# A change to a kernel

A Trainium2 kernel in raw Bass. Each change is traced through the code before it is run; then its result is given, and at the end why.

## The inputs

From the reference program:

~~~python
D_MODEL = 1024
BATCH = 1
SEQ = 256
DEPTH = 2
N_MEM = 256
EPS = 1e-6
NEG_INF = -1e30
Q_BLOCK = 128
DIFF_HEADS = 8
DIFF_QK_DIM = 64
DIFF_V_DIM = 2 * DIFF_QK_DIM
DIFF_QK_WIDTH = 2 * DIFF_HEADS * DIFF_QK_DIM
DIFF_WIDTH = DIFF_HEADS * DIFF_V_DIM
DIL_GROUPS = ((128, 1), (512, 4), (2048, 16))
N_DIL_GROUPS = len(DIL_GROUPS)
DIL_HEADS = 4
DIL_HEAD_DIM = 128
DIL_WIDTH = DIL_HEADS * DIL_HEAD_DIM
DIL_QKV_WIDTH = N_DIL_GROUPS * DIL_WIDTH
MEM_HEADS = 4
MEM_HEAD_DIM = 128
MEM_WIDTH = MEM_HEADS * MEM_HEAD_DIM
N_BRANCH = 3
REL_BUCKETS = 32
REL_MAX_DIST = 1024
N_BIAS_HEADS = DIFF_HEADS + N_DIL_GROUPS * DIL_HEADS
IN_SIZES = (DIFF_QK_WIDTH, DIFF_QK_WIDTH, DIFF_WIDTH, DIFF_WIDTH,
            DIL_QKV_WIDTH, DIL_QKV_WIDTH, DIL_QKV_WIDTH, DIL_WIDTH,
            MEM_WIDTH, MEM_WIDTH, N_BRANCH * D_MODEL)
N_IN = sum(IN_SIZES)
DEPTH_2 = 4
N_MIXERS = 3
HEAD_DIM = 64
RMS_EPS = 1e-6
SWA_Q_HEADS = D_MODEL // HEAD_DIM
SWA_KV_HEADS = SWA_Q_HEADS // 4
def setup_inputs(seed=0):
    out = dict(first_inputs(seed))
    for name, value in second_inputs(seed + 1).items():
        if name != "x":
            out[name + "_2"] = value
    return out
def setup_inputs(seed=0):
    import zlib
    import numpy as np
    out = dict(_drawn_inputs(seed))
    spreads = {}
    factors = {'g_norm': 3.313,
     'g_mem': 8.0,
     'swa_sinks_2': 8.0,
     'gla_b_gate_2': 5.036,
     'gla_head_norm_2': 5.271}
    for name, (base, spread) in spreads.items():
        noise = np.random.default_rng([zlib.crc32(name.encode()), seed]).standard_normal(out[name].shape)
        drawn = base * np.exp(spread * noise) if base else spread * noise
        out[name] = __import__('jax').numpy.asarray(drawn.astype(out[name].dtype))
    for name, factor in factors.items():
        out[name] = (out[name] * factor).astype(out[name].dtype)
    return out
~~~

## The kernel

This version passes the check below. Parts that the changes do not touch are left out, as marked.

~~~python
import math
from contextlib import ExitStack
import numpy as np
import concourse.bass as bass
from concourse import mybir
F32 = mybir.dt.float32
F32R = mybir.dt.float32r
ALU = mybir.AluOpType
ACT = mybir.ActivationFunctionType
AXX = mybir.AxisListType.X
P = 128
D = 1024
# ... lines 13 to 15 left out
EPS = 1e-6
# ... lines 17 to 20 left out
NSPL = 7
# ... lines 22 to 27 left out
    half, max_exact = 16, 8
# ... lines 29 to 46 left out
    inv = (1.0 / (np.float32(150000.0) ** (np.arange(0, 64, 2, dtype=np.float32) / np.float32(64)))
           ).astype(np.float32)
# ... lines 49 to 76 left out
    up = (j[:, None] <= j[None, :]).astype(np.float32)
# ... lines 78 to 88 left out
    def up(self, event, by=1):
        name = event[0]
        self.n[name] = self.n.get(name, 0) + by
        if self.real:
            assert self.value[event] == self.n[name], event
        else:
            assert event not in self.value, event
            self.value[event] = self.n[name]
        return self.handle(name), by
    def at(self, event):
        if self.real:
            return self.handle(event[0]), self.value[event]
        return self.handle(event[0]), 0
class Engine:
    def __init__(self, e):
        self.e, self.met = e, {}
    def wait_ge(self, sem, value):
        if self.e is not None and self.met.get(id(sem), 0) < value:
            self.met[id(sem)] = value
            self.e.wait_ge(sem, value)
    def then_inc(self, sem, by):
        return self
# ... lines 111 to 114 left out
    def activation(self, out, a, func, bias=0.0, scale=1.0, accum=None):
        return self.e.activation(out, a, func, bias=bias, scale=scale, accum_out=accum) if self.e else self
    def tensor_copy(self, out, a):
        return self.e.tensor_copy(out, a) if self.e else self
    def tensor_tensor(self, out, a, b, op):
        return self.e.tensor_tensor(out, a, b, op) if self.e else self
    def tensor_scalar(self, out, a, s1, s2, op0, op1=None):
        if not self.e:
            return self
        return self.e.tensor_scalar(out, a, s1, None, op0) if op1 is None else self.e.tensor_scalar(out, a, s1, s2, op0, op1)
    def scalar_tensor_tensor(self, out, a, s, b, op0, op1):
        return self.e.scalar_tensor_tensor(out=out, in0=a, scalar=s, in1=b, op0=op0, op1=op1) if self.e else self
    def tensor_reduce(self, out, a, op, negate=False):
        return self.e.tensor_reduce(out, a, AXX, op, negate=negate) if self.e else self
    def reciprocal(self, out, a):
        return self.e.reciprocal(out, a) if self.e else self
# ... lines 131 to 138 left out
        self.ps, self.S, self.W = ps, S, W
# ... lines 140 to 143 left out
        self.ps, self.S, self.W = s.ps[:, k, :], s.S[:, 520 * k:520 * k + 514], s.W[:, 768 * k:768 * k + 512]
# ... lines 145 to 147 left out
        self.hi, self.lo = hi, lo
        self.tok = [[[], []] for _ in range(8)]
        self.tok_hi = [[[], []] for _ in range(8)]
        self.free = [[] for _ in range(8)]
# ... lines 152 to 160 left out
class Sub:
    def __init__(self, A, b0):
        self.A, self.b0 = A, b0
        self.hi, self.lo = A.hi[:, b0:8, :], A.lo[:, b0:8, :]
    def write(self, b, n, toks, ts, hi):
        self.A.write(self.b0 + b, n, toks, ts, hi)
    def waits(self, b, n):
        return self.A.waits(self.b0 + b, n)
# ... lines 169 to 175 left out
        self.kind, self.n, self.name, self.s, self.kw = kind, n, name, 0, kw
# ... lines 177 to 184 left out
        self.i, self.r, self.ld, self.n, self.ada, self.ends, self.land = i, r, ld, n, ada, None, 0
class Memory:
    def __init__(self, nc, ctx, I, C, out):
        def sb(name, shape, dt=F32):
            return ctx.enter_context(nc.sbuf_tensor(name, shape, dt))
        self.I, self.C, self.out = I, C, out
# ... lines 191 to 193 left out
        self.X = sb("X", [P, 2, D])
# ... lines 195 to 208 left out
        self.sel = sb("sel", [P, 16], F32R)
        self.S = [sb(f"S{j}", [P, 1040]) for j in range(2)]
        self.W = [sb(f"W{j}", [P, 1536]) for j in range(2)]
# ... lines 212 to 218 stand in the diff
    res, at = [], 0
    for c0, n in segs:
        res.append((at, n, w[r0:r0 + nk * P, c0:c0 + n].rearrange("(c p) n -> p c n", p=P)))
        at += n
    return res
def unit_pieces(key, w, K, segs):
    return [("w", key, cseg(w, k * 256, 2, segs)) for k in range(K // 256)]
def layer1_pieces(I, l):
    wi = I["w_in"][l]
    res = []
    def add(key, w, K, segs):
        res.extend(unit_pieces(key, w, K, segs))
    def mkv(l):
        for u in range(2):
            add(("mkv", l, u), I["w_mem_kv"][l], D, [(u * 512, 512)])
    if l == 0:
        mkv(0)
        mkv(1)
    def g(o, gi):
        return (OFF[o] + gi * 512 + pr * 256, 256)
    pr = 0
    add(("dil", l, 0, 3), wi, D, [g("lv", 0), g("lv", 1)])
    add(("mq", l), wi, D, [(OFF["mq"], 512)])
    add(("mg", l), wi, D, [(OFF["mg"], 512)])
    for pr in range(2):
        add(("dil", l, pr, 0), wi, D, [g("lq", 0), g("lq", 1)])
        add(("dil", l, pr, 1), wi, D, [g("lq", 2), g("lk", 2)])
        add(("dil", l, pr, 2), wi, D, [g("lk", 0), g("lk", 1)])
        if pr:
            add(("dil", l, pr, 3), wi, D, [g("lv", 0), g("lv", 1)])
        add(("dil", l, pr, 4), wi, D, [g("lv", 2), (OFF["lg"] + pr * 256, 256)])
    for hf in range(2):
        for i in (2, 3, 1, 0):
            add(("diff", l, hf, i), wi, D, [(i * 1024 + hf * 512, 512)])
    for u in range(2):
        add(("gate", l, 2, u), wi, D, [(OFF["mgate"] + 2048 + u * 512, 512)])
        add(("ym", l, u), I["w_br_mem"][l], 512, [(u * 512, 512)])
    for u in range(2):
        add(("gate", l, 1, u), wi, D, [(OFF["mgate"] + 1024 + u * 512, 512)])
        add(("yb", l, u), I["w_br_dil"][l], 512, [(u * 512, 512)])
    for u in range(2):
        add(("gate", l, 0, u), wi, D, [(OFF["mgate"] + u * 512, 512)])
    for u in range(2):
        add(("ya", l, u), I["w_br_diff"][l], D, [(u * 512, 512)])
    for u in range(2):
        add(("wo", l, u), I["w_out"][l], D, [(u * 512, 512)])
    return res
def layer2_pieces(I, l):
    res = []
    def add(key, w, K, segs):
        res.extend(unit_pieces(key, w, K, segs))
    kind, j = l % 3, l // 3
    if kind == 0:
        for u in (2, 0, 1):
            add(("swa", l, u), I["swa_w_in_2"][j], D, [(u * 512, 512)])
        wo = I["swa_w_o_2"][j]
    elif kind == 1:
        for u in (2, 0, 1, 3, 4, 5):
            add(("gla", l, u), I["gla_w_in_2"][j], D, [(u * 512, 512)])
        wo = I["gla_w_o_2"][j]
    else:
        for u in (4, 0, 2, 1, 3, 5):
            add(("fox", l, u), I["fox_w_in_2"][j], D, [(u * 512, 512)])
        wo = I["fox_w_o_2"][j]
    for kh in range(2):
        for u in range(2):
            add(("wo2", l, u, kh), wo[kh * 512:kh * 512 + 512, :], 512, [(u * 512, 512)])
    for u in range(12):
        if u < 11:
            add(("gu", l, u), I["ffn_w_gu_2"][l], D, [(u * 256, 256), (DFF + u * 256, 256)])
        if u > 0:
            v = u - 1
            for w, kc in {8: [(8, 0)], 9: [(8, 1), (9, 0), (9, 1)]}.get(v, [(v, 0), (v, 1)]):
                res.append(("w", ("dn", l, w), [("dn", 0, I["ffn_w_down_2"][l][w * 256 + kc * P:w * 256 + kc * P + P, :])]))
    return res
def turning(key):
    name, last = key[0], key[-1]
# ... lines 296 to 298 left out
def spread(main, extra, skip, end):
    ok = [skip <= i < len(main) - end and not any(turning(m[1]) for m in main[max(0, i - 5):i + 2])
          and main[i][1][0] not in ("diff", "gate", "ym", "yb", "swa", "gla", "fox", "wo2") for i in range(len(main))]
    gave, seen = 0, 0
    res = []
    for i, m in enumerate(main):
        res.append(m)
        seen += ok[i]
        want = len(extra) * seen // max(1, sum(ok)) if ok[i] else 0
        while gave < want:
            res.append(extra[gave])
            gave += 1
    assert gave == len(extra)
    return res
def weight_stream(I):
# ... lines 314 to 323 stand in the diff
        self.M, self.e, self.at, self.up = M, Engine(eng), tally.at, tally.up
        self.HT, self.OT = TA(M.HTh, M.HTl), TA(M.OTh, M.OTl)
        self.slots = [Slot(M.AB[j], M.S[j], M.W[j]) for j in range(2)]
        for j, sl in enumerate(self.slots):
            sl.j = j
        self.gfree, self.gheld, self.gage = [[] for _ in range(4)], [False] * 4, [0] * 4
        self.pfree, self.pbusy = [[] for _ in range(NB)], [False] * NB
        self.smn, self.nid = 0, 0
        self.pend, self.live, self.place, self.age = [], [None] * 2, list(self.slots), 0
        self.stream = weight_stream(M.I)
        self.piece, self.half, self.halves, self.adaq, self.held, self.steps = 0, 0, [], [], 0, 0
# ... lines 335 to 341 stand in the diff
        self.later, self.rests, self.early, self.soon, self.seats = [], [], None, [], False
        self.seat, self.clk, self.loose = None, {"PE": 0, "DVE": 0, "ACT": 0}, []
        self.afree, self.aheld, self.bclk = [[] for _ in range(4)], [False] * 4, [0] * 8
    def h_none(self, *a):
        pass
    h_load = h_memset = h_piece = h_split = h_rest = h_ada = h_add = h_mod = h_mm = h_mm1 = h_none
# ... lines 348 to 354 stand in the diff
        return sem, self.nid
    def gbank(self):
        if self.seats:
# ... lines 358 to 363 left out
    def smc(self, n):
        if self.smn % SM + n > SM:
            self.smn += SM - self.smn % SM
        a = self.smn % SM
        self.smn += n
        return self.M.sm[:, a:a + n]
    def blk(self, n):
        return Blk(self, n)
    def mk_blk(self, n):
        def fits():
            return any(not any(self.pbusy[k:k + n]) for k in range(NB - n + 1)) and (
                self.pbusy.count(False) >= n + 2 or not self.busy())
        if self.seats and self.busy() and not fits():
            self.advance(lambda: fits() or not self.busy())
        return Blk(self, n)
    def busy(self):
        return bool(self.pend) or bool(self.loose) or any(x is not None for x in self.live)
    def spend(self, engine, us, ready=0):
# ... lines 382 to 407 left out
    def advance(self, done=None):
# ... lines 409 to 460 left out
        return Unit(kind, len(ops), name, ops=ops, ends=[begin], age=self.age, b={}, **kw)
    def heads(self, name, t, bias=False, **kw):
# ... lines 463 to 465 left out
        for kc in range(w):
# ... lines 467 to 520 left out
        self.soon = [x for x in self.soon if x[0] > 0]
# ... lines 522 to 528 left out
        kind, key, segs = self.stream[i]
# ... lines 530 to 554 left out
        p.ends = self.spend("ACT", 1.05, p.land)
# ... lines 556 to 559 left out
    def ada(self, p):
        l, u, k = p.ada
        if k == 0:
            self.acc = self.blk(2)
        done = ("ve_ada", p.ada)
        self.h_ada(self.M.raw[:, p.r], k, self.acc, p.ld, done)
        self.raw_free[p.r] = [done]
        self.freed[p.r] = self.spend("DVE", 1.5, p.land)
        if k == 3:
            self.adaq.append((l, u, self.acc, done, p.i))
# ... lines 570 to 577 left out
    def urgent(self):
        for k, (_, n, _) in enumerate(self.halves):
            p = [p for p in self.todo if p.ada is None and p.n == n]
            if p:
                if p[0].ends is None and p[0].land > self.clk["ACT"] + 0.3:
                    return
                made = p[0].ends if p[0].ends is not None else self.clk["ACT"] + 1.05
                if max(self.clk["DVE"], made) + 1.24 + 1.2 > self.clk["PE"] + 2.75 * k:
                    self.put(p[0])
    def filling(self):
        res = []
# ... lines 589 to 604 left out
    def take(self, key, ahead=True):
        if ahead:
            self.refill()
        elif not self.halves:
            self.refill(1)
        k, n, lo = self.halves.pop(0)
        assert k == key, (k, key)
        for p in [p for p in self.todo if p.ada is None and p.n == n]:
            self.put(p)
        self.held += 1
        self.steps += 1
        return n, lo
    def give(self, n, used):
# ... lines 618 to 665 stand in the diff
    def gemm(self, A, b0, key, K, modes, evac):
        if self.seats:
            self.advance(lambda: self.gheld.count(False) > (1 if key[0] == "gla" and key[2] == 5 else 2))
        gs, nk = [], K // P
        for _ in range(2):
# ... lines 671 to 708 left out
        done = self.new("ve_ev")
        self.spend("DVE", 0.7, self.spend("ACT", 0.62, self.clk["PE"]))
        self.h_silu(blk.a[:, g * 512:g * 512 + 512], ps[:, :], full, blk.w, self.new("ac_ev"), done)
        blk.tok = blk.tok + [done]
        return [done]
    def load(self, queue, name, dst, src, waits=()):
        ev = (name, "in")
        self.h_load(queue, ev, dst, src, waits)
        return ev
    def mean(self, t, N):
        q, done = self.smc(1), self.new("ve_n")
        self.h_mean(q, N.n4[:, 2 * t:2 * t + 1], N.n4[:, 2 * t + 1:2 * t + 2], N.sq[t], done)
        return q, done
    def rstd(self, q, have, r=None):
        r = self.smc(1) if r is None else r
        done = self.new("po_r")
        self.h_pow(q, r, have, done)
        return r, done
    def square(self, N, t, u, src, ready, tmp):
        done = self.new("ac_sq")
# ... lines 729 to 734 left out
        c, done = slice(u * 512, u * 512 + 512), self.new("ve_n")
        self.h_xa(N.row[t].a[:, c], src, N.A.a[:, c], ready, N.A.tok + N.row[t].w, done)
        N.row[t].tok = N.row[t].tok + [done]
    def row_gain(self, name, src, queue="POOL"):
        b = self.mk_blk(4)
        b.tok = [self.load(queue, name, b.a, src.unsqueeze(0).to_broadcast([P, D]), b.w)]
        return b
    def rstd_of(self, ss, n, mult, ready):
        ms, r = self.smc(n), self.smc(n)
        mean, done = self.new("ve_n"), self.new("po_r")
# ... lines 745 to 747 left out
        g, tr = self.gbank(), self.new("pe_tr")
        self.h_tr(g, src, ready, self.gfree[g], tr)
        return g, tr
    def affine(self, t, c, g, tr, scol, bcol, ctok, hn=False):
        tmp, have = self.mk_blk(2), self.new("ac_tr" if c else "ve_tr")
# ... lines 753 to 755 left out
    def split_tr(self, t, c, g, dst, tmp, have, const=1.0):
        hi, lo = self.new("ac_tr"), self.new("ve_tr")
        src = (self.M.GB[g][:, :] if tmp is None else tmp.a).rearrange("p (k q) -> p k q", k=4)
# ... lines 759 to 765 left out
    def to_T(self, src, ready, dst, scol=None, bcol=None, const=1.0, ctok=(), nk=8, hn=False):
# ... lines 767 to 779 left out
        part = make(0)
# ... lines 781 to 787 left out
        part = make(1)
# ... lines 789 to 798 left out
    def normed(self, N, factor=None):
# ... lines 800 to 829 left out
    def setup(self):
        M, I, C = self.M, self.M.I, self.M.C
# ... lines 832 to 840 left out
        rows = ((0, 8, I["c_2"].rearrange("l (a p) -> (l a) p", p=P)),
                (8, 10, I["gla_head_norm_2"].rearrange("l (a p) -> (l a) p", p=P)))
        for r0, r1, src in rows:
# ... lines 844 to 908 left out
        for r, _ in u["bias"]:
# ... lines 910 to 1057 left out
        done = [self.new("ve_n"), self.new("ve_n")]
# ... lines 1059 to 1063 left out
        M, I, memb, b0, d0, self.trmem = self.M, self.M.I, self.memb, self.mk_blk(8), [], []
# ... lines 1065 to 1077 left out
        self.xtok = [[self.tx], [self.tx]]
# ... lines 1079 to 1084 left out
        N, d1 = Norm(self, self.gn), [None, None]
# ... lines 1086 to 1110 left out
        part = [make(0), make(1)]
# ... lines 1112 to 1119 left out
    def layer1(self, l):
        M, I = self.M, self.M.I
        HT, OT, gemm = self.HT, self.OT, self.gemm
# ... lines 1123 to 1179 left out
        to, blocks = {"n": [0, 0]}, {"free": False}
# ... lines 1181 to 1197 left out
        mg = merged.a.rearrange("p (t d) -> p t d", t=2)
# ... lines 1199 to 1209 left out
        def y_of(key, b0, K, u, gb, first):
            last = []
            def ev(g, ps, full):
                gated = self.new("ve_ev")
# ... lines 1214 to 1217 left out
                added = None if first else self.new("ve_ev" if end else "po_ev")
# ... lines 1219 to 1227 left out
        for u in range(2):
            gb = gate_of(2, u)
# ... lines 1230 to 1232 left out
        for u in range(2):
            gb = gate_of(1, u)
# ... lines 1235 to 1240 left out
        N = Norm(self, self.row_gain("gn1", I["g_norm"][1]) if l == 0 else None)
# ... lines 1242 to 1248 left out
        def merge(t):
            self.refill(4 + t)
            self.rest()
            def part(c):
# ... lines 1253 to 1258 left out
        last = self.apart(HT, ("wo", l, 1), resid(1))
# ... lines 1260 to 1263 left out
        gb = self.row_gain("gf", I["g_final"])
        N2 = self.modulated(0, 0)
        xg, by_gain = [self.mk_blk(4) for _ in range(2)], [[], []]
# ... lines 1267 to 1274 left out
        def both_norms(t):
            m, have = self.mean(t, N)
            q, sums, total = self.smc(2), self.new("ve_n"), self.new("ve_n")
# ... lines 1278 to 1283 left out
        def make(t):
            part = then(t)
            r, tr = r1[t]
            for u in range(2):
                c, done = slice(u * 512, u * 512 + 512), self.new("ve_n")
                self.h_by(M.X[:, t, c], xg[t].a[:, c], r, [tr] + by_gain[t], done)
                self.xtok[t] = self.xtok[t] + [done]
            xg[t].release(self.xtok[t])
# ... lines 1292 to 1304 stand in the diff
        xs = self.M.X[:, t, u * 512:u * 512 + 512]
        if gb is None:
            self.h_addx(xs, ps, full, list(self.xtok[t]), added)
            read = added
        else:
            self.h_resid(xs, tmp, ps, gb.a[:, u * 512:u * 512 + 512], full, gb.tok, list(self.xtok[t]), read, added)
        N.nx[t].append(added)
        def sums():
# ... lines 1313 to 1321 left out
        M, j = self.M, l // 3
# ... lines 1323 to 1406 left out
        src = wb.a[:, 0:P].rearrange("p (c n) -> p c n", n=16)
        tl = self.load("POOL", name, src, w.rearrange("(c p) n -> p c n", p=P), wb.w)
        lo = self.new("ve_ev")
# ... lines 1410 to 1414 left out
        g, full = self.gbank(), self.new("pe_nar")
# ... lines 1416 to 1422 left out
        M, V, R, st = self.M, [self.glaV, None], [None, None], {"n": [0, 0]}
# ... lines 1424 to 1428 left out
        aT, wg, bgt, tmp = self.mk_blk(1), self.mk_blk(2), self.mk_blk(2), self.mk_blk(4)
        tw = self.load("POOL", "wgu", wg.a[0:16, :], M.I["gla_w_gate_up_2"][0], wg.w)
        tb = self.load("POOL", "bgt", bgt.a, M.I["gla_b_gate_2"].to_broadcast([P, 512]), bgt.w)
        g, full = self.narrow()
        F = {"g": g, "full": full, "aT": aT, "wg": wg, "tw": tw, "bgt": bgt, "tb": tb, "la": la, "tmp": tmp}
# ... lines 1434 to 1496 left out
        M, vb, st = self.M, [self.foxv, None], {"t": [], "n": [0, 0]}
# ... lines 1498 to 1501 left out
        g, full = self.narrow()
        F = {"g": g, "full": full, "zt": zt, "fb": fb, "tbf": tbf, "z8": z8, "cum": cb.a, "tcm": tcm}
# ... lines 1504 to 1519 left out
        done = []
# ... lines 1521 to 1554 left out
    def out_proj(self, l, end):
# ... lines 1556 to 1575 left out
        gb = self.mod_row(l, 16)
        N = self.modulated(l, 1)
        ws = {}
        def part(t, u, h, late=False):
# ... lines 1580 to 1599 left out
        last = ([part(0, u, h) for u in range(2) for h in range(2)], [part(1, 0, 0)],
                [part(1, 0, 1), part(1, 1, 0), part(1, 1, 1, True)])
        self.turn(last, self.normed(N), self.ffn_head(l))
    def ffn_head(self, l):
        act, made = self.mk_blk(2), []
        self.ffn0 = act, made
        def ev(t, ps, full):
            tmp = self.mk_blk(2)
            tanh, gated, u = self.new("ac_ev"), self.new("ve_ev"), self.new("ve_ev")
# ... lines 1609 to 1613 left out
    def ffn(self, l):
        M, OT = self.M, self.OT
        acc_free = self.slots[0].ps_free + self.slots[1].ps_free
        act, made = self.ffn0
# ... lines 1618 to 1635 left out
        for v in range(1, 11):
# ... lines 1637 to 1639 left out
            def ev(g, ps, full):
# ... lines 1641 to 1645 left out
                self.h_gu(1, ps[:, :], full, tmp, None, keep["g"], u, (b0, OT.waits(b0, 2)), hi, lo, v == 10)
# ... lines 1647 to 1651 left out
            if v == 6:
                gb = self.mod_row(l, 40)
# ... lines 1654 to 1664 left out
            if v == 8:
                N = self.modulated(l + 1, 0) if l < 3 else Norm(self, self.row_gain("fn", M.I["final_norm_2"]))
            if v < 10:
                down(v - 1)
        ws = {}
        def part(t, v, ns, late=False):
# ... lines 1671 to 1691 left out
        last = ([part(0, 8, (0, 1)), part(0, 9, (0, 1)), part(0, 10, (0,)), part(0, 10, (1,))],
                [part(1, 8, (0, 1)), part(1, 9, (0, 1))], [part(1, 10, (0,)), part(1, 10, (1,), l < 3)])
        if l < 3:
            head = (self.swa_head, self.gla_head, self.fox_head)[(l + 1) % 3](l + 1)
# ... lines 1696 to 1706 stand in the diff
    def run(self):
        M = self.M
        self.setup()
        for l in range(2):
            self.layer1(l)
        for l in range(4):
            end = (self.swa_layer, self.gla_layer, self.fox_layer)[l % 3](l)
            self.out_proj(l, end)
            stored = self.ffn(l)
# ... lines 1716 to 1719 left out
        self.o, self.A, self.key, self.evac, self.steps, self.ns, self.g, self.ahead = o, A, key, evac, 4, [], None, True
# ... lines 1721 to 1731 left out
        n, lo = self.ns[i]
        done = (("pe_first", "pe_w")[t], n)
# ... lines 1734 to 1754 left out
        self.tok = []
    def release(self, toks):
        for j in range(self.k, self.k + self.n):
            self.o.pbusy[j] = False
            self.o.pfree[j] = list(toks)
class Norm:
    def __init__(self, o, A, B=None):
        self.n4, self.A, self.B, self.nx, self.sq, self.row = o.smc(4), A, B, [[], []], [[], []], [None, None]
# ... lines 1763 to 1767 left out
class TensorE(Order):
# ... lines 1769 to 1773 left out
        e, M = self.e, self.M
# ... lines 1775 to 1812 left out
        e, M = self.e, self.M
# ... lines 1814 to 1828 left out
        e, M = self.e, self.M
# ... lines 1830 to 1835 left out
        e, M = self.e, self.M
# ... lines 1837 to 1842 left out
        e, M = self.e, self.M
# ... lines 1844 to 1851 left out
        e, M = self.e, self.M
# ... lines 1853 to 1856 left out
        e, M = self.e, self.M
# ... lines 1858 to 1861 left out
        e, M = self.e, self.M
# ... lines 1863 to 1870 left out
        e, M = self.e, self.M
# ... lines 1872 to 1878 left out
        e, M, HT = self.e, self.M, self.HT
# ... lines 1880 to 1883 left out
        for kc in range(8):
# ... lines 1885 to 1889 left out
        e, M = self.e, self.M
# ... lines 1891 to 1906 left out
        e, M = self.e, self.M
# ... lines 1908 to 1922 left out
    def h_down1(self, t, ns, b, s, lo, end, done):
        e, M, OT = self.e, self.M, self.OT
        e.wait_ge(*self.at(lo))
        for x in OT.tok[b][t]:
            e.wait_ge(*self.at(x))
        a = (OT.hi[:, b, t * P:t * P + P], OT.lo[:, b, t * P:t * P + P])
        for n in ns:
            mm = self.three(M.AB[t][:, n, :], a, (M.whi[:, s, n, :], M.wlo[:, s, n, :]), False, end)
        mm.then_inc(*self.up(done))
# ... lines 1932 to 1992 left out
    def h_dil(self, u, what, kc):
        e, M, sl, hh, B = self.e, self.M, u["sl"], u["h"], u["B"]
        j = hh % 2
        W = sl.W[:, :].rearrange("p (n q) -> p n q", n=6)
# ... lines 1997 to 2111 left out
class ScalarE(Order):
# ... lines 2113 to 2136 left out
    def h_square(self, tmp, xs, added, out, done):
        e = self.e
        e.wait_ge(*self.at(added))
        for t in tmp.w:
            e.wait_ge(*self.at(t))
        e.activation(tmp.a, xs, ACT.Square, scale=1.0 / 32, accum=out).then_inc(*self.up(done))
# ... lines 2143 to 2150 left out
    def h_affine(self, g, tmp, c, hn, scol, bcol, tr, ctok, done):
# ... lines 2152 to 2156 left out
        for i in range(4):
            kc = i % 2 if hn else 4 * c + i
            a = e.activation(tmp.a[:, i * P:i * P + P], self.M.GB[g][:, i * P:i * P + P], ACT.Identity,
                             bias=0.0 if bcol is None else bcol[:, kc:kc + 1], scale=scol[:, kc:kc + 1])
# ... lines 2161 to 2175 left out
    def h_w16(self, src, tl, hi, lo, prev):
# ... lines 2177 to 2180 left out
        e.activation(self.M.w16h, src, ACT.Copy).then_inc(*self.up(hi))
    def h_sel(self, b, tsel, done):
        self.e.wait_ge(*self.at(tsel))
        self.e.activation(self.M.sel[:, :], b.a[:, 0:16], ACT.Copy).then_inc(*self.up(done))
    def soft_log(self, tmp, ready, key):
        e = self.e
        e.wait_ge(*self.at(ready))
        e.activation(tmp, tmp, ACT.Exp, scale=-1.0).then_inc(*self.up(("ac_log", (key, 0))))
        e.wait_ge(*self.at(("ac_log", (key, 0))))
        e.activation(tmp, tmp, ACT.Ln, bias=1.0).then_inc(*self.up(("ac_log", (key, 1))))
# ... lines 2191 to 2194 left out
    def h_foxz(self, i, F):
# ... lines 2196 to 2198 left out
        elif i == 3:
            for t in [("pe_fox", 3)] + self.w16_free:
                e.wait_ge(*self.at(t))
            e.activation(M.w16[:, :], M.GB[F["g"]][:, 0:256], ACT.Copy).then_inc(*self.up(("ac_fox", 3)))
        elif i == 4:
            e.wait_ge(*self.at(("ve_fox", 4)))
            e.activation(M.w16[64:128, :], F["zt"].a[64:128, :], ACT.Copy).then_inc(*self.up(("ac_fox", 4)))
    def h_gu0(self, ps, tmp, act, full, free, tanh, gated, u):
# ... lines 2207 to 2210 left out
        e.activation(tmp.a[:, 0:256], ps[:, 0:256], ACT.Tanh, scale=0.5).then_inc(*self.up(tanh))
    def h_gu(self, part, ps, full, tmp, tanh, gated, u, dst, hi, lo, end):
        e, OT = self.e, self.OT
        if part == 0:
# ... lines 2215 to 2217 left out
            e.activation(tmp.a[:, 0:512], ps, ACT.Tanh, scale=0.5).then_inc(*self.up(tanh))
            return
        b0, free = dst
        e.wait_ge(*self.at(u))
        for t in free:
# ... lines 2223 to 2228 stand in the diff
            S4 = sl.S[:, 0:1024].rearrange("p (n k) -> p n k", n=4)
            e.wait_ge(*self.at(u.ev("ve", "max")))
            for n in range(4):
                ex = e.activation(S4[:, n, :], S4[:, n, :], ACT.Exp, bias=u["nm"][:, n:n + 1], accum=u["su"][:, n:n + 1])
            ex.then_inc(*self.up(u.ev("ac", "e")))
        elif what == "cp":
            for x in [u.ev("pe", "tr")] + sl.W_free:
                e.wait_ge(*self.at(x))
            e.activation(sl.W[:, 0:512], self.bank_ps(u["b"]["tr", 0]), ACT.Copy).then_inc(*self.up(u.ev("ac", "w")))
        elif what == "sq":
            e.wait_ge(*self.at(u.ev("pe", "pv")))
            for t in range(2):
                sq = e.activation(sl.W[:, 1024 + t * P:1024 + t * P + P], self.bank_ps(u["b"]["pv", 0])[:, t * P:t * P + P],
                                  ACT.Square, accum=u["ss"][:, t:t + 1])
            sq.then_inc(*self.up(u.ev("ac", "sq")))
    def h_mem(self, u, what):
# ... lines 2245 to 2254 left out
        elif what == "cp":
            for x in [u.ev("pe", "tr")] + sl.W_free:
                e.wait_ge(*self.at(x))
            e.activation(sl.W[:, 0:512], self.bank_ps(u["b"]["tr", 0]), ACT.Copy).then_inc(*self.up(u.ev("ac", "w")))
        elif what == "hi":
            self.round_head(u, h)
    def round_head(self, u, b):
# ... lines 2262 to 2264 left out
        e.activation(self.OT.hi[:, b, :], u["tmp"].a, ACT.Copy).then_inc(*self.up(u.ev("ac", "hi")))
    def h_dil(self, u, what, kc):
# ... lines 2267 to 2271 left out
        elif what == "cp":
# ... lines 2273 to 2276 left out
            W = sl.W[:, :].rearrange("p (n q) -> p n q", n=6)
# ... lines 2278 to 2288 left out
    def h_four(self, u, what, kc):
        e, M, sl, t = self.e, self.M, u["sl"], u["t"]
        K = (t + 1) * P
        if what == "exp":
# ... lines 2293 to 2295 left out
            for i in range(4):
                ex = e.activation(sl.S[:, i * K:i * K + K], lg[:, i // 2, i % 2 * K:i % 2 * K + K], ACT.Exp,
                                  bias=u["nm"][:, i:i + 1], scale=0.125, accum=u["su"][:, i:i + 1])
# ... lines 2299 to 2328 left out
    def h_gla(self, u, what):
# ... lines 2330 to 2335 left out
        elif what == "xc":
# ... lines 2337 to 2339 left out
            e.activation(u["hb"][3], self.bank_ps(u["b"]["x", 0])[:, 0:P], ACT.Copy,
                         scale=128 ** -0.5).then_inc(*self.up(u.ev("ac", "xc")))
    def h_fin(self, u, what):
# ... lines 2343 to 2346 left out
        for t in range(2):
            sq = e.activation(u["own"][:, t * 256:t * 256 + 256], self.bank_ps(u["b"]["pv", 0])[:, t * 256:t * 256 + 256], ACT.Square,
                              accum=u["ss"][:, t:t + 1])
        sq.then_inc(*self.up(u.ev("ac", "sq")))
class VectorE(Order):
# ... lines 2352 to 2359 left out
    def h_ada(self, rw, k, acc, ld, done):
# ... lines 2361 to 2366 left out
        for c in range(2):
            cc = c8[:, 2 * k + c:2 * k + c + 1]
            if k == 0 and c == 0:
                op = e.tensor_scalar(acc.a, rw[:, c, :], cc, None, ALU.mult)
            else:
                prev = ("ve_ada", (done[1], 0)) if c else ("ve_ada", done[1][:2] + (k - 1,))
# ... lines 2373 to 2383 stand in the diff
        e = self.e
        e.wait_ge(*self.at(tanh))
        e.scalar_tensor_tensor(out, out, 1.0, ps, ALU.add, ALU.mult).then_inc(*self.up(done))
    def h_gate(self, m, gq, ps, full, ready, free, gated, prev, added, end):
# ... lines 2388 to 2391 left out
        e.scalar_tensor_tensor(m if added is None else gq, gq, 1.0, ps, ALU.add, ALU.mult).then_inc(*self.up(gated))
        if end:
            e.wait_ge(*self.at(gated))
            e.wait_ge(*self.at(prev))
            e.tensor_tensor(m, m, gq, ALU.add).then_inc(*self.up(added))
    def h_mean(self, q, s0, s1, ready, done):
# ... lines 2398 to 2400 left out
        e.tensor_scalar(q, s0, s1, EPS, ALU.add, ALU.add).then_inc(*self.up(done))
    def h_mean2(self, q, m, s0, s1, ready, have, sums, done):
# ... lines 2403 to 2405 left out
        e.tensor_tensor(q[:, 0:1], s0, s1, ALU.add).then_inc(*self.up(sums))
        e.wait_ge(*self.at(sums))
        e.wait_ge(*self.at(have))
        e.scalar_tensor_tensor(q[:, 1:2], m, EPS, q[:, 0:1], ALU.mult, ALU.add).then_inc(*self.up(done))
# ... lines 2410 to 2414 left out
    def h_xa(self, out, src, gain, ready, waits, done):
# ... lines 2416 to 2419 left out
        e.tensor_tensor(out, src, gain, ALU.mult).then_inc(*self.up(done))
    def h_rows(self, out, src, r, other, op, waits, done):
        e = self.e
        for t in waits:
            e.wait_ge(*self.at(t))
        e.scalar_tensor_tensor(out, src, r, other, ALU.mult, op).then_inc(*self.up(done))
    def h_rstd(self, ss, ms, r, n, mult, ready, mean, done):
        e = self.e
        e.wait_ge(*self.at(ready))
        e.tensor_scalar(ms, ss, mult, EPS, ALU.mult, ALU.add).then_inc(*self.up(mean))
# ... lines 2430 to 2487 left out
    def h_resid(self, xs, tmp, ps, gate, full, gtok, ready, gated, added):
        e = self.e
        e.wait_ge(*self.at(full))
        for t in gtok + tmp.w:
            e.wait_ge(*self.at(t))
        e.tensor_tensor(tmp.a, ps, gate, ALU.mult).then_inc(*self.up(gated))
        e.wait_ge(*self.at(gated))
        for t in ready:
            e.wait_ge(*self.at(t))
        e.tensor_tensor(xs, xs, tmp.a, ALU.add).then_inc(*self.up(added))
# ... lines 2498 to 2542 left out
    def h_foxz(self, i, F):
        e, M = self.e, self.M
        fb = F["fb"].a
        z, bf, tp = (fb[:, 32 * n:32 * n + 32] for n in range(3))
# ... lines 2547 to 2550 left out
        elif i == 1:
# ... lines 2552 to 2557 left out
            e.scalar_tensor_tensor(tp, z, -1.0, z, ALU.mult, ALU.max).then_inc(*self.up(("ve_log", "fox")))
# ... lines 2559 to 2576 left out
    def h_gu0(self, ps, tmp, act, full, free, tanh, gated, u):
        e, g = self.e, tmp.a[:, 0:256]
        e.wait_ge(*self.at(tanh))
        e.scalar_tensor_tensor(g, g, 1.0, ps[:, 0:256], ALU.add, ALU.mult).then_inc(*self.up(gated))
        e.wait_ge(*self.at(gated))
# ... lines 2582 to 2584 left out
    def h_gu(self, part, ps, full, tmp, tanh, gated, u, dst, hi, lo, end):
        e, OT = self.e, self.OT
        g, up = tmp.a[:, 0:512], tmp.a[:, 512:1024]
        if part == 0:
            e.wait_ge(*self.at(tanh))
            e.scalar_tensor_tensor(g, g, 1.0, ps, ALU.add, ALU.mult).then_inc(*self.up(gated))
            return
        e.wait_ge(*self.at(full))
        e.wait_ge(*self.at(gated))
        for t in tmp.w:
            e.wait_ge(*self.at(t))
        e.scalar_tensor_tensor(up, g, 0.5, ps, ALU.mult, ALU.mult).then_inc(*self.up(u))
        if end:
            b0 = dst[0]
            e.wait_ge(*self.at(hi))
# ... lines 2600 to 2605 stand in the diff
        if what == "max":
            (r, tb), lg = u["bias"][0], M.AB[u["b"]["lg", 0] // 2 - 2]
            for x in [u.ev("pe", "lg"), tb] + sl.S_free:
                e.wait_ge(*self.at(x))
# ... lines 2610 to 2616 left out
        elif what == "w":
            rc, r1 = u["rc"], u["r1"]
            e.wait_ge(*self.at(u.ev("ac", "e")))
            e.reciprocal(rc, u["su"]).then_inc(*self.up(self.link(u, 0)))
# ... lines 2621 to 2629 left out
        elif what == "oc":
            e.wait_ge(*self.at(u.ev("ac", "sq")))
# ... lines 2632 to 2666 left out
    def gated(self, u, gate, gtok):
# ... lines 2668 to 2676 left out
    def h_dil(self, u, what, kc):
        e, M, sl, hh, B = self.e, self.M, u["sl"], u["h"], u["B"]
        if what == "max":
# ... lines 2680 to 2684 left out
            for gi in range(3):
                r, tb = u["bias"][gi]
# ... lines 2687 to 2795 left out
    def h_load(self, queue, ev, dst, src, waits):
        if queue != "POOL":
            return
        for t in waits:
            self.e.wait_ge(*self.at(t))
        self.e.dma_start(dst, src).then_inc(*self.up(ev, 16))
    def h_add(self, ev, dst, src, waits):
        for t in waits:
            self.e.wait_ge(*self.at(t))
        self.e.dma_add(dst, src).then_inc(*self.up(ev, 16))
# ... lines 2806 to 2841 left out
    def h_load(self, queue, ev, dst, src, waits):
        if queue != "SP":
            return
        for t in waits:
            self.e.wait_ge(*self.at(t))
        self.e.dma_start(dst, src).then_inc(*self.up(ev, 16))
# ... lines 2848 to 2894 left out
~~~

## The check

Each version is built for the chip and then run in the instruction-level simulator with its race detector on. The run must end, and the outputs must be finite and agree with the reference within bounds. A version can fail by a data race, a semaphore race, a deadlock, NaN or inf, wrong values, a read of memory that it has not written, or a refusal by the build. The simulator fills memory that was never written with NaN and refuses most reads of bytes that still belong to an earlier tile.

## Change 1, to the kernel above

~~~diff
--- before.py
+++ after.py
@@ -212,7 +212,7 @@
         self.GB = [ctx.enter_context(nc.psum_tensor(f"G{i}", [P, 512], F32)) for i in range(4)]
         self.AB = [ctx.enter_context(nc.psum_tensor(f"A{i}", [P, 2, 512], F32)) for i in range(2)]
         self.kvs = nc.dram_tensor("kv_scratch", (2, P, D), F32, kind="Internal").ap()
-        self.part = nc.dram_tensor("mod_parts", (4, P, 6 * D), F32, kind="Internal").ap()
+        self.part = nc.dram_tensor("mod_parts", (4, 3, P, 2 * D), F32, kind="Internal").ap()
         self.mrows = nc.dram_tensor("mod_rows", (4, 64, P), F32, kind="Internal").ap()
         self.scratch = nc.dram_tensor("bias_scratch", (20, 64, 512), F32, kind="Internal").ap()
 def cseg(w, r0, nk, segs):
@@ -314,10 +314,10 @@
     def ada(*ls):
         return [("ada", (l, u, k), cseg(I["ada_w_2"][l], k * 256, 2, [(u * 512, 512)]))
                 for l in ls for u in range(12) for k in range(4)]
-    res = spread(layer1_pieces(I, 0) + layer1_pieces(I, 1), ada(0) + ada(1) + ada(2)[:10], 10, 24)
+    res = spread(layer1_pieces(I, 0) + layer1_pieces(I, 1), ada(0) + ada(1)[:18], 10, 24)
     for l in range(4):
-        extra = (ada(2)[10:44], ada(2)[44:] + ada(3)[:28], ada(3)[28:], [])[l]
-        res += spread(layer2_pieces(I, l), extra, 0, (8, 8, 50, 0)[l])
+        extra = (ada(1)[18:] + ada(2)[:16], ada(2)[16:] + ada(3)[:16], ada(3)[16:], [])[l]
+        res += spread(layer2_pieces(I, l), extra, 0, (8, 8, 30, 0)[l])
     return res
 class Order:
     def __init__(self, M, tally, eng):
@@ -335,7 +335,7 @@
         self.raw_free, self.todo, self.freed, self.landed = [[] for _ in range(NRAW)], [], [-9] * NRAW, -9
         self.spl_free = [[] for _ in range(NSPL)]
         self.acc = None
-        self.sums, self.mod_ev, self.deferred, self.scr, self.step = [], {}, [], [], None
+        self.wrote, self.mod_ev, self.deferred, self.scr, self.step = [], {}, [], [], None
         self.bias_free, self.bias_at = [[] for _ in range(6)], list(range(6))
         self.w16_free = []
         self.mkvb = []
@@ -348,7 +348,7 @@
     h_copy = h_silu = h_tanh = h_gate = h_square = h_rstd = h_mean = h_pow = h_rows = h_none
     h_tr = h_affine = h_split_tr = h_cols = h_lam = h_btab = h_bias = h_addx = h_resid = h_none
     h_spread = h_mean2 = h_by = h_xa = h_gu0 = h_gu0_tr = h_narrow = h_rope = h_kvT = h_none
-    h_gu = h_down = h_down1 = h_end = h_none
+    h_gu = h_down = h_down1 = h_last_gain = h_last_rows = h_end = h_none
     h_diff = h_mem = h_dil = h_four = h_bring = h_w16 = h_sel = h_foxz = h_gla = h_mask = h_identr = h_fin = h_glaz = h_none
     def new(self, sem):
         self.nid += 1
@@ -618,48 +618,47 @@
         self.held -= 1
         self.spl_free[n % NSPL] = [used]
     def ada_out(self, l, u, b, acc):
-        n, rows = 12 * l + u, self.M.part[l][0:64, u * 512:u * 512 + 512]
-        wrote = (f"part{n % 3}", n)
-        before = [(f"part{n % 3}", n - 3)] if n > 2 else []
-        self.h_load("SP", wrote, rows, b.a[0:64, :], [acc] + before)
-        def add():
-            ev = (f"fold{n % 3}", n)
-            before = [(f"fold{n % 3}", n - 3)] if n > 2 else []
-            self.h_add(ev, rows, b.a[64:P, :], [wrote] + before)
-            b.release([ev])
-            self.sums.append(ev)
-            if u == 11:
-                self.soon += [[at, lambda h=h: self.fold(l, h)] for at, h in ((3, 32), (6, 16), (8, 8), (10, 4))]
-                self.soon += [[12, lambda: self.mod_load(l)]]
-        self.soon.append([2, add])
-    def fold(self, l, h):
-        part = self.M.part[l].rearrange("r (k c) -> (r k) c", c=2048)
-        ev = (f"half{l}", h)
-        self.h_add(ev, part[0:3 * h, :], part[3 * h:6 * h, :], self.sums)
-        self.sums = [ev]
-    def mod_load(self, l):
+        n, part = 12 * l + u, self.M.part[l, u // 4][:, u % 4 * 512:u % 4 * 512 + 512]
+        wrote = (f"part{n % 4}", n)
+        before = [(f"part{n % 4}", n - 4)] if n > 3 else []
+        self.h_load("SP", wrote, part, b.a, [acc] + before)
+        b.release([wrote])
+        self.wrote.append(wrote)
+        if u % 4 == 3:
+            src, self.wrote = self.wrote, []
+            for k in range(5):
+                self.soon.append([4 + 3 * k, lambda k=k: self.fold(l, u // 4, k, src)])
+            self.soon.append([19, lambda: self.mod_load(l, u // 4)])
+    def fold(self, l, g, k, src):
+        part, h = self.M.part[l, g], 64 >> k
+        self.h_add((f"half{(3 * l + g) % 2}", (l, g, k)), part[0:h, :], part[h:2 * h, :], [(f"half{(3 * l + g) % 2}", (l, g, k - 1))] if k else src)
+    def mod_load(self, l, g):
         M, b = self.M, self.mk_blk(4)
-        parts = b.a[0:48, 0:640].rearrange("a (r p) -> a r p", p=P)
-        gain = b.a[0:48, 768:896]
-        rows = M.part[l][0:4, :].rearrange("r (a p) -> a r p", p=P)
-        bias = M.I["ada_b_2"][l].rearrange("(a p) -> a p", p=P)
-        tg = [self.load("POOL", f"mg{l}{j}", b.a[24 * j:24 * j + 24, 768:896],
-                        M.I["norm_gain_2"][l][j].rearrange("(a p) -> a p", p=P).unsqueeze(0).to_broadcast([3, 8, P]), b.w)
-              for j in range(2)]
-        tb = self.load("POOL", f"mb{l}", parts[:, 4, :], bias, b.w)
-        tp = self.load("POOL", f"mp{l}", parts[:, 0:4, :], rows, b.w + self.sums)
-        self.sums = []
+        parts = b.a[0:16, 0:640].rearrange("a (r p) -> a r p", p=P)
+        gain, scaled = b.a[0:16, 768:896], b.a[0:16, 896:1024]
+        n, bias = 3 * l + g, M.I["ada_b_2"][l].rearrange("(a p) -> a p", p=P)[16 * g:16 * g + 16, :]
+        name = f"rows{n % 2}"
+        self.h_load("POOL", (name, (n, 0)), parts[:, 4, :], bias, b.w)
+        if g != 1:
+            gains = M.I["norm_gain_2"][l][g // 2].rearrange("(a p) -> a p", p=P).unsqueeze(0).to_broadcast([2, 8, P])
+            self.h_load("POOL", (name, (n, 1)), gain, gains, b.w)
+        ready = [(name, (n, 2))]
+        self.h_load("POOL", ready[0], parts[:, 0:4, :], M.part[l, g][0:4, :].rearrange("r (a p) -> a r p", p=P),
+                    b.w + [(f"half{n % 2}", (l, g, 4))])
         def made():
-            summed, scaled = ("ve_mod", (l, 0)), ("ve_mod", (l, 1))
-            self.h_mod(b.a[0:48, 640:768], parts.rearrange("a r p -> a p r"), gain, b.a[0:48, 896:1024], [tp, tb] + tg, summed, scaled)
-            self.mod_ev[l] = [self.load("POOL", f"mod{l}", M.mrows[l][0:48], b.a[0:48, 640:768], [summed])]
-            self.mod_ev[l] += [self.load("POOL", f"mod{l}{j}", M.mrows[l][48 + 8 * j:56 + 8 * j],
-                                         b.a[24 * j + 8:24 * j + 16, 896:1024], [scaled]) for j in range(2)]
-            b.release(self.mod_ev[l])
-        self.soon.append([3, made])
+            summed, done = ("ve_mod", (l, g, 0)), ("ve_mod", (l, g, 1))
+            self.h_mod(b.a[0:16, 640:768], parts.rearrange("a r p -> a p r"), gain, scaled, ready, summed, done, g != 1)
+            evs = [(f"mod{n % 2}", (n, k)) for k in range(2 if g != 1 else 1)]
+            self.h_load("POOL", evs[0], M.mrows[l][16 * g:16 * g + 16], b.a[0:16, 640:768], [summed])
+            if g != 1:
+                self.h_load("POOL", evs[1], M.mrows[l][48 + 4 * g:56 + 4 * g], scaled[8 - 4 * g:16 - 4 * g, :], [done])
+            for c in {0: (0, 8, 48), 1: (16, 24), 2: (32, 40, 56)}[g]:
+                self.mod_ev[l, c] = evs[-1]
+            b.release(evs[-1:])
+        self.soon.append([4, made])
     def mod_row(self, l, c):
         b, src = self.mk_blk(4), self.M.mrows[l, c:c + 8, :].rearrange("c p -> (c p)")
-        b.tok = [self.load("POOL", f"mr{l}_{c}", b.a, src.unsqueeze(0).to_broadcast([P, D]), b.w + self.mod_ev[l])]
+        b.tok = [self.load("POOL", f"mr{l}_{c}", b.a, src.unsqueeze(0).to_broadcast([P, D]), b.w + [self.mod_ev[l, c]])]
         return b
     def modulated(self, l, jn):
         return Norm(self, self.mod_row(l, 48 + 8 * jn), self.mod_row(l, 24 * jn))
@@ -1292,13 +1291,23 @@
             return part
         self.turn(last.both(), make, head)
         gb.release(by_gain[1])
-    def final_norm(self, t, N, gb, dst):
-        r, tr = self.rstd(*self.mean(t, N))
-        ends = [self.new("ve_n"), self.new("ve_n")]
-        for u in range(2):
-            self.h_rows(dst(u), self.M.X[:, t, u * 512:u * 512 + 512], r, gb.a[:, u * 512:u * 512 + 512], ALU.mult,
-                        [tr] + N.nx[t] + N.sq[t] + gb.tok, ends[u])
-        return ends
+    def last_part(self, t, i, gb, yb, full, F):
+        tmp, c = self.mk_blk(2), slice(i * 512, i * 512 + 512)
+        ps, xs = self.M.AB[t][:, i, :], self.M.X[:, t, c]
+        gated, added, sq = self.new("ve_ev"), self.new("ve_ev"), self.new("ac_sq")
+        self.h_resid(xs, tmp, ps, gb.a[:, c], full, gb.tok, list(self.xtok[t]), gated, added)
+        self.h_square(tmp, xs, added, F["s"][:, i:i + 1], sq)
+        F["tmp"].append((tmp, sq))
+        F["sq"].append(sq)
+        F["x"].append(added)
+    def last_rows(self, t, fn, tgain, yb, F):
+        root, half, rows = self.new("ac_sq"), self.new("ac_ev"), self.new("ve_n")
+        xs, ys = ([a[:, c:c + 512] for c in (0, 512)] for a in (self.M.X[:, t, :], yb.a[:, t * D:t * D + D]))
+        steps = {k: self.new("ve_n") for k in ("bias", "xg", "mean", "inv", "sq", "r")}
+        self.h_last_rows(xs, ys, fn.a, F["s"], F["w"], F["sq"], F["x"], [tgain] + yb.w, steps, root, half, rows)
+        for tmp, sq in F["tmp"]:
+            tmp.release([sq])
+        return half, rows
     def residual(self, gb, u, t, ps, full, N, late=False):
         tmp = self.mk_blk(2)
         read, added = self.new("ve_ev"), self.new("ve_ev")
@@ -1696,11 +1705,24 @@
             self.turn(last, self.normed(N), head)
             return None
         yb = self.mk_blk(8)
-        stored = []
+        stored, tgain = [], self.new("ve_n")
+        self.h_last_gain(N.A, tgain)
         for t in range(2):
-            for f in last[0] if t == 0 else last[1] + last[2]:
+            F = dict(s=self.smc(2), w=self.smc(6), tmp=[], sq=[], x=[])
+            for f in (last[0] if t == 0 else last[1])[:2]:
                 f()
-            for u, d in enumerate(self.final_norm(t, N, N.A, lambda u: yb.a[:, t * D + u * 512:t * D + u * 512 + 512])):
+            for i in range(2):
+                for kc in range(2):
+                    if (10, kc) not in ws:
+                        ws[(10, kc)] = self.take(("dn", l, 10))
+                    s, lo = ws[(10, kc)]
+                    done = ("pe_dn", (l, t, 10, i, kc))
+                    self.h_down1(t, (i,), 4 + kc, s % NSPL, lo, kc == 1, done)
+                    if t and i:
+                        self.give(s, done)
+                        OT.free[4 + kc] = [done]
+                self.last_part(t, i, gb, yb, done, F)
+            for u, d in enumerate(self.last_rows(t, N.A, tgain, yb, F)):
                 stored.append(self.load("SP", f"out{t}{u}", M.out[0][t * P:t * P + P, u * 512:u * 512 + 512],
                                         yb.a[:, t * D + u * 512:t * D + u * 512 + 512], [d]))
         return stored
@@ -2223,6 +2245,14 @@
             e.wait_ge(*self.at(t))
         e.activation(OT.hi[:, b0:b0 + 2, :].rearrange("p a c -> p (a c)"), tmp.a[:, 512:1024],
                      ACT.Copy).then_inc(*self.up(hi))
+    def h_last_rows(self, xs, ys, gain, s, w, sq, x, ready, steps, root, half, rows):
+        e = self.e
+        e.wait_ge(*self.at(sq[1]))
+        e.wait_ge(*self.at(steps["bias"]))
+        e.activation(w[:, 1:2], s[:, 1:2], ACT.Sqrt, bias=w[:, 0:1], scale=1.0).then_inc(*self.up(root))
+        e.wait_ge(*self.at(steps["xg"]))
+        e.wait_ge(*self.at(steps["r"]))
+        e.activation(ys[0], ys[0], ACT.Copy, scale=w[:, 5:6]).then_inc(*self.up(half))
     def h_diff(self, u, what):
         e, sl = self.e, u["sl"]
         if what == "exp":
@@ -2373,11 +2403,13 @@
                 e.wait_ge(*self.at(prev))
                 op = e.scalar_tensor_tensor(acc.a, rw[:, c, :], cc, acc.a, ALU.mult, ALU.add)
             op.then_inc(*self.up(done if c else ("ve_ada", (done[1], 0))))
-    def h_mod(self, m, parts, gain, scaled, ready, summed, done):
+    def h_mod(self, m, parts, gain, scaled, ready, summed, done, scale):
         e = self.e
         for x in ready:
             e.wait_ge(*self.at(x))
         e.tensor_reduce(m, parts, ALU.add).then_inc(*self.up(summed))
+        if not scale:
+            return
         e.wait_ge(*self.at(summed))
         e.scalar_tensor_tensor(scaled, m, 1.0, gain, ALU.add, ALU.mult).then_inc(*self.up(done))
     def h_silu(self, out, ps, full, free, tanh, done):
@@ -2600,6 +2632,31 @@
             e.tensor_tensor(OT.lo[:, b0:b0 + 2, :].rearrange("p a c -> p (a c)"), up,
                             OT.hi[:, b0:b0 + 2, :].rearrange("p a c -> p (a c)").bitcast(F32),
                             ALU.subtract).then_inc(*self.up(lo))
+    def h_last_gain(self, fn, done):
+        e = self.e
+        for x in fn.tok:
+            e.wait_ge(*self.at(x))
+        e.tensor_scalar(fn.a, fn.a, -0.5, None, ALU.mult).then_inc(*self.up(done))
+    def h_last_rows(self, xs, ys, gain, s, w, sq, x, ready, steps, root, half, rows):
+        e = self.e
+        e.wait_ge(*self.at(sq[0]))
+        e.tensor_scalar(w[:, 0:1], s[:, 0:1], EPS, None, ALU.add).then_inc(*self.up(steps["bias"]))
+        for y in ready + [x[0]]:
+            e.wait_ge(*self.at(y))
+        e.tensor_tensor(ys[0], xs[0], gain[:, 0:512], ALU.mult).then_inc(*self.up(steps["xg"]))
+        e.wait_ge(*self.at(steps["bias"]))
+        e.wait_ge(*self.at(sq[1]))
+        e.tensor_scalar(w[:, 2:3], s[:, 1:2], w[:, 0:1], None, ALU.add).then_inc(*self.up(steps["mean"]))
+        e.wait_ge(*self.at(root))
+        e.reciprocal(w[:, 3:4], w[:, 1:2]).then_inc(*self.up(steps["inv"]))
+        e.wait_ge(*self.at(steps["mean"]))
+        e.wait_ge(*self.at(steps["inv"]))
+        e.scalar_tensor_tensor(w[:, 4:5], w[:, 3:4], w[:, 2:3], w[:, 3:4], ALU.mult, ALU.mult).then_inc(*self.up(steps["sq"]))
+        e.wait_ge(*self.at(steps["sq"]))
+        e.scalar_tensor_tensor(w[:, 5:6], w[:, 4:5], -3.0, w[:, 3:4], ALU.add, ALU.mult).then_inc(*self.up(steps["r"]))
+        e.wait_ge(*self.at(steps["r"]))
+        e.wait_ge(*self.at(x[1]))
+        e.scalar_tensor_tensor(ys[1], xs[1], w[:, 5:6], gain[:, 512:1024], ALU.mult, ALU.mult).then_inc(*self.up(rows))
     def h_diff(self, u, what):
         e, M, sl, l, j = self.e, self.M, u["sl"], u["l"], u["h"] % 4
         S = sl.S[:, 0:1024].rearrange("p (m t k) -> p m t k", t=2, m=2)
~~~

### Trace

1. Hunks in order.
   - `mod_parts` becomes `(4, 3, P, 2 * D)`.
   - The ada stream is re-split, and layer 2's `end` goes from 50 to 30.
   - `self.sums` becomes `self.wrote`, and two handlers join the `h_none` list.
   - `ada_out`/`fold`/`mod_load` work per group of four units, on semaphores `part0..3`, `half0..1`, `rows0..1`, `mod0..1`; `mod_ev` is keyed `(l, c)`.
   - `final_norm` is replaced by `last_part` and `last_rows`.
   - The last FFN tail issues `h_down1` directly for v = 10.
   - ScalarE gains `h_last_rows`; VectorE gains `h_last_gain`, `h_last_rows` and a `scale` flag in `h_mod`.

2. Stream totals. 48+18 = 66, then 30+16 = 46, 32+16 = 48, and 32+0 = 32. The sum is 192 = 4·12·4, with no piece skipped or repeated. For l = 2 the main list is fox 24 + wo2 8 + gu 44 + dn 22 = 98. With `end` 30 the eligible indices lie in 32..67, less those at or near turning ones. `want` reaches `len(extra)` at the last eligible index, so `assert gave == len(extra)` holds.

3. Are the rows ready when asked for?
   - `modulated(l+1, 0)` wants c = 48 and c = 0, both group 0. `ada(1)[:16]` lies in the layer1 stream, `ada(2)[:16]` in stream 0, `ada(3)[:16]` in stream 1. Each ends well before ffn(l) v = 8 for its l, or a whole layer earlier.
   - `mod_row(l,16)`, `mod_row(l,40)` and `modulated(l,1)` (56, 24) want groups 1 and 2. Those of l = 1 end in stream 0, those of l = 2 in stream 1, those of l = 3 in stream 2.
   - The last group of l = 3 still has 30 pieces of layer 2 after it, against delays of 19 + 4, if one tick is about one piece; the tick code is left out. Its first reader is a further layer away.
   - Keys: `{0: (0, 8, 48), 1: (16, 24), 2: (32, 40, 56)}` contain every requested c. No KeyError.

4. Folding, (l, g). The four SP stores fill `part[l, g]` columns 0..2047 over 128 rows. `64 >> k` gives h = 64, 32, 16, 8, 4, so rows 128→64→…→4, and `mod_load` reads `[0:4]`. Source and destination rows are disjoint in each add. k = 0 waits on all four `src` events, each later k on k-1, and the read on k = 4. The Trainium skill's DMA page says only the full completion count orders a dependent DMA, and every link here is such a wait. The lambdas bind `k=k`, while `u`, `l` and `src` are locals of one call, so late binding does no harm.

5. `part{n % 4}`: SP waits on event n-4 before issuing n, so increments on one semaphore are ordered. `b.release([wrote])` covers the only remaining reader of the accumulator, since the adds now read DRAM only.

6. `half{n % 2}`: group n+2's first add increments the semaphore of group n. POOL waited on group n's k = 4 in `mod_load(n)`, at delay 19. Group n+2 needs 32 more ada pieces plus 4. Issue on POOL thus follows that wait. Adjacent groups use the other semaphore.

7. `rows{n % 2}`: two or three DMAs are in flight on one semaphore, while only `(n, 2)` is waited on. Could a partial count pass? The recorded value of the last event is the sum of all, so the count is met only when each DMA has posted its full 16. Reuse by n+2 comes after POOL's store of n, which waits `summed`, which VectorE raises after that wait. Closed.

8. `mod{n % 2}`: `evs[-1]` is again the full sum, so c = 0 (written by `evs[0]`) is covered too. Reuse is less plain. Group 5's stores (l=1, g=2) may be issued before `mod_row(1, 0)` waits for group 3. Are group 3's increments ordered before group 5's? No direct POOL wait is printed. The event is in `b.release(evs[-1:])`, so the next user of those block columns waits on it. Between groups n and n+2 at least eight accumulator blocks of two are taken, besides evacuation temporaries. An accumulator on those columns gives VectorE wait → ada done → SP store → POOL fold, which precedes n+2's stores. The allocator is left out, so this stays a residual risk rather than a finding.

9. Rows and gains. Group 0 stores `scaled[8:16]` to rows 48..55, the old chunk 8..15. Group 2 has 48+8 = 56 and `scaled[0:8]`, global rows 32..39, as the old `24*1+8`. `norm_gain_2[l][g // 2]` gives 0 and 1. `[2, 8, P]` is 16 rows, equal to `gain`. In group 1 `gain` is unwritten, but `if not scale: return` stops before reading it. The VectorE operands start at partition 0; only DMAs start at 8.

10. FFN tail. For t = 0, i = 0 the two halves of v = 10 are taken; `ws` keeps them until t = 1, i = 1 gives both back. Held halves are at most 2+2+2 = 6 ≤ NSPL 7. `4 + kc` implies pairs 0, 2, 4 for v = 8, 9, 10. The line setting b0 is left out; a four-pair rotation over eight blocks gives 10 % 4 · 2 = 4. `kc == 1` closes each accumulation. VectorE reads `AB[t][:, i, :]` after `done` of kc = 1, while the PE may go on in the other 512-column half, which is another 2 KiB bank. No collision.

11. `last_part`: `h_resid` waits `full`, gate tokens, `tmp.w` and `xtok`. `h_square` waits `added`, then overwrites `tmp.a`, which `added` was the last to read. `tmp` is released with `sq` only after both chunks. `yb` 8, gate 4, gain 4 and temporaries 4 resemble the replaced path, where residual also took two-column blocks; NB is not printed.

12. `last_rows` arithmetic. With s0, s1 the scaled sums, w0 = s0+EPS, w1 = sqrt(s1+w0), w2 = m, w3 = 1/w1, w4 = w3·m·w3, w5 = (w4−3)·w3 ≈ −2/√m. The gain was multiplied by −0.5, so w5·gain = gain/√m with a Newton refinement. Both output halves have the right sign and size. The Newton step also absorbs the activation table's Sqrt error.

13. `last_rows` order. ScalarE's Sqrt waits `sq[1]` and `bias`. VectorE waits `root` before the reciprocal, and own `mean`, `inv`, `sq`, `r` before each use; the Trainium skill's VectorE page warns that a same-engine read of a fresh [P,1] value is otherwise stale. Could the two engines wait on each other? ScalarE's last instruction waits `xg` and `r`; of ScalarE's two instructions here, VectorE's path to `r` needs only `root`, issued earlier. No cycle. `ys[0]` is scaled in place after `xg`; `ys[1]` waits `r` and `x[1]`. `yb.w` and `tgain` precede `xg`, and ScalarE inherits them. Activation scale as a [P,1] pointer is an allowed operand by the skill's ScalarE page, and `bias` stays immediate for Copy. The output DMAs wait `half` and `rows`.

14. `h_last_gain` waits `fn.tok`, rewrites the gain once before the t loop, and both t iterations use it only as −0.5·gain. Its printed readers are `last_rows` alone. `smc` takes 16 columns in all for the tail; the ring size is left out.

15. Weighing. No fault follows from a printed line. The riskiest new access is the shared `mod{n % 2}` semaphore, left as a residual risk in step 8. Next is `b = 4 + kc`, fixed by the eight-block layout. The forecast is a pass, with semaphore reuse as the main doubt.

Verdict before the run: it passes the check (chance of passing: 80 in 100).

### Result

The version passed the check. It also gave the right result on a Trainium2 chip.

## Why change 1 passed

A near version failed with a semaphore race:

~~~text
SemaphoreRace: Pool (I-22255) waits for semaphore $214 s_half1 >= 144, which can be met by Pool (I-22244) (incremented it to 144) and also by Pool (I-22253) (incremented it to 160): on hardware the wait may pass after either.
~~~

From that version to this one:

~~~diff
--- before.py
+++ after.py
@@ -632,5 +632,5 @@
     def fold(self, l, g, k, src):
         part, h = self.M.part[l, g], 64 >> k
-        self.h_add((f"half{l}", (g, k)), part[0:h, :], part[h:2 * h, :], [(f"half{l}", (g, k - 1))] if k else src)
+        self.h_add((f"half{(3 * l + g) % 2}", (l, g, k)), part[0:h, :], part[h:2 * h, :], [(f"half{(3 * l + g) % 2}", (l, g, k - 1))] if k else src)
     def mod_load(self, l, g):
         M, b = self.M, self.mk_blk(4)
@@ -645,5 +645,5 @@
         ready = [(name, (n, 2))]
         self.h_load("POOL", ready[0], parts[:, 0:4, :], M.part[l, g][0:4, :].rearrange("r (a p) -> a r p", p=P),
-                    b.w + [(f"half{l}", (g, 4))])
+                    b.w + [(f"half{n % 2}", (l, g, 4))])
         def made():
             summed, done = ("ve_mod", (l, g, 0)), ("ve_mod", (l, g, 1))
~~~

It holds because each group's five adds share a semaphore only with groups an even number of places away, the nearest being two places off: `f"half{(3 * l + g) % 2}"`. `fold` calls are deferred by `4 + 3 * k`, so k = 4 comes 12 steps after k = 0. If the next group starts inside that span, its first add is issued before the earlier group's last.

The near version named the semaphore `f"half{l}"`, shared by all three groups of a layer. Each add counts 16. Five adds of the first group give 80, and four of the second give 144. The wait `s_half1 >= 144` in I-22255 is then likely the second group's k = 4 waiting for its k = 3 (I-22244). I-22253, which raised the count to 160, is likely the third group's k = 0, queued between them. Nothing orders it after that wait or after the increments that the wait counted, so either increment can meet it.

With the parity name, adjacent groups count apart. A group two places on comes 32 ada pieces later, and `mod_load` has a POOL wait on `(l, g, 4)` at delay 19. The rule, that a wait must not be meetable by another unordered increment, comes from the message. The skill's DMA page agrees: two DMAs in flight on one semaphore can satisfy a wait early.

The trace in hindsight. The forecast was right. Step 6 decided it, with "Adjacent groups use the other semaphore".

Step 6 did not ask whether adjacent groups overlap. Its order for n+2 rests on a guess about ticks, as the tick code is left out. On the likely reading, 16 ada pieces passed in at most 12 steps, so step 3's "one tick is about one piece" is doubtful. Ordering n+2 by way of that wait needs at least 15 steps over 32 pieces.

Step 15 ranked `mod{n % 2}` above `half{n % 2}`. The pass settles step 8's doubt for this schedule, and likewise the left-out limits in steps 10, 11 and 14.

To carry over. When a chain of deferred DMAs counts on a shared semaphore, compare the chain's delay span with the distance to the next chain using that name. Check that the new chain's first increment is ordered after the wait on the old chain's last event, or after that event itself.
